# A change to a kernel

A Trainium2 kernel in raw Bass. Each change is traced through the code before it is run; then its result is given, and at the end why.

## The inputs

From the reference program:

~~~python
D_MODEL = 1024
BATCH = 1
SEQ = 2048
DEPTH = 2
DEC_BATCH = 8
DEC_SEQ = 4
PAST_LEN = 4096
PAGE_SIZE = 128
HEAD_DIM = 128
H_A = 4
H_B = 4
H_C = 4
H_D = 4
W_A = H_A * HEAD_DIM
W_B = H_B * HEAD_DIM
W_C = H_C * HEAD_DIM
W_D = H_D * HEAD_DIM
CONV_W = 4
CHUNK = 64
Q_BLOCK = 128
D_BRANCHES = ((128, 1), (512, 4), (2048, 16))
D_WIN_MAX = 2048
RET_DECAY_EXP0 = 5.0
ALIBI_MAX_BIAS = 8.0
FORGET_BIAS_INIT = 3.0
EPS = 1e-6
N_EVEN = (DEPTH + 1) // 2
N_ODD = DEPTH // 2
EVEN_SPLITS = (W_A, W_A, W_A, W_A, H_A, H_A, W_B, W_B, W_B, W_B)
ODD_SPLITS = (W_C, W_C, W_C, W_C, H_C, W_D, W_D, W_D, W_D)
EVEN_IN = 4 * W_A + 2 * H_A + 4 * W_B
ODD_IN = 4 * W_C + H_C + 4 * W_D
kernel_name = 'hybrid_deltanet_retention_fox_dilated_step'
F32 = jnp.float32
~~~

The reference program's inputs, by name, type and shape:

~~~text
x_prompt: float32 [1, 2048, 1024]
x_sample: float32 [8, 4, 1024]
cache_fox_k: float32 [320, 1, 128, 4, 128]
cache_fox_v: float32 [320, 1, 128, 4, 128]
cache_fox_logf: float32 [320, 1, 128, 4]
page_table: int32 [8, 32]
cache_win_k: float32 [1, 8, 2048, 4, 128]
cache_win_v: float32 [1, 8, 2048, 4, 128]
state_delta: float32 [1, 8, 4, 128, 128]
state_delta_conv: float32 [1, 8, 3, 1536]
state_ret: float32 [1, 8, 4, 128, 128]
norm_even: float32 [1, 1024]
w_in_even: float32 [1, 1024, 4104]
conv_w: float32 [1, 4, 1536]
a_log: float32 [1, 4]
dt_bias: float32 [1, 4]
a_norm: float32 [1, 128]
b_norm: float32 [1, 512]
w_out_even: float32 [1, 1024, 1024]
norm_odd: float32 [1, 1024]
w_in_odd: float32 [1, 1024, 4100]
c_q_norm: float32 [1, 128]
c_k_norm: float32 [1, 128]
f_bias: float32 [1, 4]
d_q_norm: float32 [1, 128]
d_k_norm: float32 [1, 128]
w_out_odd: float32 [1, 1024, 1024]
~~~

## The kernel

This version passes the check below. Parts that the changes do not touch are left out, as marked.

~~~python
from contextlib import ExitStack
import numpy as np
import concourse.bass as bass
from concourse import mybir
from concourse.alu_op_type import AluOpType as ALU
F32 = mybir.dt.float32
I32 = mybir.dt.int32
ACT = mybir.ActivationFunctionType
X = mybir.AxisListType.X
P = 128
D_MODEL = 1024
KT = D_MODEL // P
T = 2048
TILES = T // P
B = 8
L = 4
TS = B * L
NT = T + TS
CH = 416
NC = NT // CH
H = 4
HD = H * P
G = 4
PAGE = 128
NPG = 32
NPHYS = 320
WBUF = 2048
WT = 7
EPS = 1e-6
BIG = 1e30
SCALE = P ** -0.5
EVEN_OFF = {"A": (0, 512, 1024, 1536), "B": (2056, 2568, 3080, 3592)}
# ... lines 33 to 39 stand in the diff
    lower = i[:, None] > i[None, :]
    c = {
        "ident": np.eye(P), "ones": np.ones((P, P)),
        "not_lower": np.where(lower, 0, BIG), "not_causal": np.where(lower, BIG, 0),
        "diag16": i[:, None] // 16 == i[None, :] // 16,
    }
    for s in (16, 32, 64):
        c[f"under{2 * s}"] = (i[:, None] // (2 * s) == i[None, :] // (2 * s)) & (i[:, None] // s > i[None, :] // s)
# ... lines 48 to 57 left out
    c["s_cols"] = np.broadcast_to((s[None, :] // L == np.arange(B)[:, None]).reshape(1, -1), (P, B * TS))
    c["s_rows"] = pad(s[:, None] // L == np.arange(B)[None, :])
    r = np.arange(4 * H)
    c["head_cols"] = pad((r[:, None] // L == np.arange(HD)[None, :] // P))
# ... lines 62 to 67 left out
    def bias(d, h):
# ... lines 69 to 78 left out
    names, cols, at = {}, [], 0
# ... lines 80 to 89 left out
    for h in range(H):
# ... lines 91 to 95 left out
        ds = s[None, :] - s[:, None]
# ... lines 97 to 113 left out
def clear(nc, sems):
    with nc.Block() as block:
        @block.gpsimd
        def _(pool):
            for s in sems[0::5]:
                pool.sem_clear(s)
        @block.vector
        def _(dve):
            for s in sems[1::5]:
                dve.sem_clear(s)
        @block.scalar
        def _(act):
            for s in sems[2::5]:
                act.sem_clear(s)
        @block.sync
        def _(sp):
            for s in sems[3::5]:
                sp.sem_clear(s)
        @block.tensor
        def _(pe):
            for s in sems[4::5]:
                pe.sem_clear(s)
class Chip:
    pass
def load_tokens(nc, k, io):
    with ExitStack() as c:
        sem = lambda n: c.enter_context(nc.semaphore(n))
        const_loaded, vec_loaded = sem("const_loaded"), sem("vec_loaded")
# ... lines 142 to 147 stand in the diff
        vectors = [(k.g_even, io.norm_even[0].rearrange("(k p) -> p k", p=P)),
                   (k.g_odd, io.norm_odd[0].rearrange("(k p) -> p k", p=P)),
                   (k.b_norm, io.b_norm[0].rearrange("(k p) -> p k", p=P)),
                   (k.vec[:, 0:1], io.a_norm[0].unsqueeze(1)), (k.vec[:, 1:2], io.c_q_norm[0].unsqueeze(1)),
                   (k.vec[:, 2:3], io.c_k_norm[0].unsqueeze(1)), (k.vec[:, 3:4], io.d_q_norm[0].unsqueeze(1)),
                   (k.vec[:, 4:5], io.d_k_norm[0].unsqueeze(1)),
                   (k.small[32:36, 0:1], io.a_log[0].unsqueeze(1)), (k.small[32:36, 1:2], io.dt_bias[0].unsqueeze(1)),
# ... lines 155 to 157 left out
        def _(sp):
            sp.dma_start(k.pack, io.c_pack).then_inc(const_loaded, 16)
            sp.dma_start(conv_rows[0:24, :], io.state_delta_conv[0].rearrange("b r c -> (b r) c")).then_inc(rows_loaded, 16)
            sp.dma_start(conv_rows[24:28, :], io.conv_w[0]).then_inc(rows_loaded, 16)
            for t in range(TILES + 1):
                if t >= 2:
                    sp.wait_ge(x_turned, 2 * (t - 1))
                src = io.x_prompt[0, t * P:(t + 1) * P, :] if t < TILES else io.x_sample.rearrange("b l d -> (b l) d")
                n = P if t < TILES else TS
                sp.dma_start(xrow[0:n, t % 2, :], src).then_inc(x_loaded[t % 2], 16)
# ... lines 168 to 173 stand in the diff
            pe.wait_ge(rows_loaded, 32)
            for j in range(12):
                last = pe.transpose(k.ps[2][:, j * 28:(j + 1) * 28], conv_rows[:, j * P:(j + 1) * P], k.c("ident")[0:28, 0:28])
            last.then_inc(rows_turned, 1)
            for t in range(TILES + 1):
                n = P if t < TILES else TS
                pe.wait_ge(x_loaded[t % 2], 16 * (t // 2 + 1))
                for half, copied in ((0, left_copied), (1, right_copied)):
# ... lines 182 to 187 left out
                    last.then_inc(x_turned, 1)
        @block.vector
        def _(dve):
            dve.wait_ge(rows_turned, 1)
            dve.tensor_copy(k.conv_cols.rearrange("p a b -> p (a b)"), k.ps[2][:, 0:336]).then_inc(rows_copied, 1)
            for t in range(TILES + 1):
                n = P if t < TILES else TS
                dve.wait_ge(x_turned, 2 * t + 1)
                dve.tensor_copy(k.xT[:, 0:4, t * P:t * P + n],
                                k.ps[0].rearrange("p (j n) -> p j n", j=4)[:, :, 0:n]).then_inc(left_copied, 1)
        @block.scalar
        def _(act):
            for t in range(TILES + 1):
                n = P if t < TILES else TS
# ... lines 202 to 208 stand in the diff
        squared, summed, logged, rooted = sem("squared"), sem("summed"), sem("logged"), sem("rooted")
        sq = c.enter_context(nc.sbuf_tensor(f"sq_{layer}", [P, 2, NT], F32))
        block = c.enter_context(nc.Block())
        @block.scalar
        def _(act):
            for j in range(KT):
                if j >= 2:
                    act.wait_ge(summed, j - 1)
                act.activation(sq[:, j % 2, :], k.xT[:, j, :], ACT.Square).then_inc(squared, 1)
            act.wait_ge(summed, KT)
            for n in range(NC):
                act.activation(sq[:, 0, n * CH:(n + 1) * CH], k.ps[n][:, 0:CH], ACT.Ln, bias=k.eps,
                               scale=1.0 / D_MODEL).then_inc(logged, 1)
            act.wait_ge(logged, NC)
            act.activation(k.rstd[:, :], sq[:, 0, :], ACT.Exp, scale=-0.5).then_inc(rooted, 1)
        @block.tensor
        def _(pe):
            for j in range(KT):
                pe.wait_ge(squared, j + 1)
                for n in range(NC):
                    last = pe.matmul(k.ps[n][:, 0:CH], k.c("ones"), sq[:, j % 2, n * CH:(n + 1) * CH],
                                     start=(j == 0), stop=(j == KT - 1))
                last.then_inc(summed, 1)
    clear(nc, [squared, summed, logged, rooted])
def row_gates_even(nc, k, io):
    with ExitStack() as c:
        sem = lambda n: c.enter_context(nc.semaphore(n))
        w_loaded, w_zero, w_scaled = sem("gw_loaded"), sem("gw_zero"), sem("gw_scaled")
        row_ready, row_taken = sem("row_ready"), sem("row_taken")
        a_step, d_step = sem("gate_act"), sem("gate_dve")
        turned, cols_ready, stored = sem("gates_turned"), sem("gate_cols"), sem("g_stored")
# ... lines 240 to 244 left out
        block = c.enter_context(nc.Block())
        HI = slice(32, 36)
        @block.sync
        def _(sp):
            sp.wait_ge(w_zero, 1)
            wv = io.w_in_even[0].rearrange("(k p) c -> p k c", p=P)
            sp.dma_start(w[:, :, 0:4], wv[:, :, 2048:2052]).then_inc(w_loaded, 16)
            sp.dma_start(w[:, :, 32:36], wv[:, :, 2052:2056]).then_inc(w_loaded, 16)
            sp.dma_start(reset[HI, :], io.c_reset.broadcast_to([4, NT])).then_inc(w_loaded, 16)
            sp.wait_ge(d_step, 6)
            sp.dma_start(io.scr_g, rows[HI, :]).then_inc(stored, 16)
            sp.wait_ge(stored, 16)
        @block.vector
        def _(dve):
            dve.memset(w[:, :, :], 0.0).then_inc(w_zero, 1)
            dve.wait_ge(w_loaded, 48)
            dve.tensor_tensor(w[:, :, :], w[:, :, :], repeat(k.g_even, 2, 36), ALU.mult).then_inc(w_scaled, 1)
# ... lines 262 to 266 left out
            dve.tensor_scalar(rows[0:4, :], tmp[0:4, :], 0.5, 0.5, ALU.mult, ALU.add).then_inc(d_step, 1)
            dve.tensor_scalar(tmp2[HI, :], rows[HI, :], k.small[HI, 1:2], 0.0, ALU.add, ALU.max).then_inc(d_step, 1)
            dve.wait_ge(a_step, 4)
            dve.wait_ge(d_step, 2)
            dve.tensor_tensor(tmp2[HI, :], tmp2[HI, :], tmp[HI, :], ALU.add).then_inc(d_step, 1)
# ... lines 272 to 276 left out
            dve.tensor_tensor_scan(rows[HI, :], reset[HI, :], tmp2[HI, :], 0.0, ALU.mult, ALU.add).then_inc(d_step, 1)
# ... lines 278 to 285 left out
        def _(act):
            act.wait_ge(row_taken, NC)
            act.activation(tmp[0:4, :], rows[0:4, :], ACT.Tanh, scale=0.5).then_inc(a_step, 1)
            act.activation(tmp[HI, :], rows[HI, :], ACT.Abs, bias=k.small[HI, 1:2]).then_inc(a_step, 1)
            act.wait_ge(a_step, 2)
            act.activation(tmp[HI, :], tmp[HI, :], ACT.Exp, scale=-1.0).then_inc(a_step, 1)
            act.wait_ge(a_step, 3)
            act.activation(tmp[HI, :], tmp[HI, :], ACT.Ln, bias=k.one[HI, :]).then_inc(a_step, 1)
            act.activation(k.small[HI, 3:4], k.small[HI, 0:1], ACT.Exp).then_inc(a_step, 1)
        @block.tensor
        def _(pe):
            pe.wait_ge(w_scaled, 1)
            for n in range(NC):
                if n >= 2:
                    pe.wait_ge(row_taken, n - 1)
                for j in range(KT):
                    last = pe.matmul(k.ps[n % 2][0:36, 0:CH], w[:, j, :], k.xT[:, j, n * CH:(n + 1) * CH],
                                     start=(j == 0), stop=(j == KT - 1))
                last.then_inc(row_ready, 1)
            pe.wait_ge(d_step, 6)
            for half in range(2):
                pe.matmul(k.ps[2 + half][:, 0:324], k.c("ones"), k.zero[:, 0:324], start=True, stop=True)
                for t in range(9 * half, 17 if half else 9):
                    m = P if t < TILES else TS
                    a = 36 * (t - 9 * half)
# ... lines 311 to 344 stand in the diff
            pe.wait_ge(proj_taken, at - 1)
        for j in range(KT):
            last = pe.matmul(k.ps[at % 2][:, 0:CH], k.w[:, j, m * P:(m + 1) * P],
                             k.xT[:, j, n * CH:(n + 1) * CH], start=(j == 0), stop=(j == KT - 1))
        last.then_inc(proj_ready, 1)
    def vector(dve, at):
        m, n = ORDER[at // NC], at % NC
        dve.wait_ge(proj_ready, at + 1)
        for out, a, b in dst(m, n):
            r = k.rstd[:, n * CH + a:n * CH + b]
# ... lines 355 to 360 left out
    return [w_loaded, w_scaled, proj_ready, proj_taken], next_sync, next_pool, tensor, vector
ORDER = (3, 0, 1, 2)
PROJ = 4 * NC
SUMS = 2
def feature_sums(pe, k, src):
    for n in range(NC):
        last = pe.matmul(k.ps[SUMS + n][:, 0:CH], k.c("ones"), src[:, n * CH:(n + 1) * CH], start=True, stop=True)
    return last
class Order:
    def __init__(self, eng, sem):
        self.eng, self.sem, self.n = eng, sem, 0
    def after(self, ins):
        ins.then_inc(self.sem, 1)
        self.n += 1
        self.eng.wait_ge(self.sem, self.n)
def head_A(nc, k, io, h):
    with ExitStack() as c:
        sbuf = lambda n, s: c.enter_context(nc.sbuf_tensor(n, s, F32))[:]
        sem = lambda n: c.enter_context(nc.semaphore(n))
# ... lines 380 to 382 left out
        Kb, DT, A, N, NTr, N2, N2T, N4 = [grp[:, i, :] for i in range(8)]
# ... lines 384 to 392 left out
        sq = raw[:, 1, 0:NT]
        O = raw[:, 0, 0:NT]
# ... lines 395 to 407 left out
        s = {n: sem(n) for n in names}
        block = c.enter_context(nc.Block())
# ... lines 410 to 413 left out
        def _(sp):
            sp.dma_start(g_row, io.scr_g[bass.ds(h, 1), :].broadcast_to([P, NT])).then_inc(s["g_loaded"], 16)
            sp.wait_ge(s["conv_out"], 1)
            for m in range(3):
                col = bass.ds(h * P + m * HD, P)
                sp.dma_start(io.out_delta_conv_prompt[0, 0, :, col], convr[0:3, m * P:(m + 1) * P]).then_inc(s["out_stored"], 16)
# ... lines 420 to 422 left out
            sp.dma_start(S0, io.state_delta[0, :, bass.ds(h, 1), :, :].rearrange("b o k v -> k (b o) v")).then_inc(s["s_loaded"], 16)
            sp.wait_ge(s["s_kept"], TILES)
            sp.dma_start(io.out_delta_prompt[0, 0, bass.ds(h, 1)].rearrange("o k v -> (o k) v"), S[:, TILES % 2, :]).then_inc(s["out_stored"], 16)
            sp.wait_ge(s["sn_kept"], 1)
            sp.dma_start(io.out_delta_sample[0, :, bass.ds(h, 1), :, :].rearrange("b o k v -> k (b o) v"), S0).then_inc(s["out_stored"], 16)
# ... lines 428 to 430 left out
            sp.dma_start(io.scr_o[bass.ds(h, 1)].rearrange("o p n -> (o p) n"), O).then_inc(s["out_stored"], 16)
            sp.wait_ge(s["out_stored"], 16 * 9)
        @block.gpsimd
        def _(pool):
            p_pool(pool)
        @block.tensor
        def _(pe):
# ... lines 438 to 442 left out
            for at in range(PROJ):
# ... lines 444 to 446 left out
                if at == 13 or at == 18:
                    m = 0 if at == 13 else 1
                    pe.wait_ge(s["sq_done"], m + 1)
                    if m:
                        pe.wait_ge(s["ln_done"], NC)
# ... lines 452 to 475 left out
            for gi, (t0, ng, w) in enumerate(groups):
# ... lines 477 to 493 left out
                def turn(bank, src):
# ... lines 495 to 498 left out
                    last.then_inc(s["rows_turned"], 1)
# ... lines 500 to 738 left out
        def _(act):
            a = Order(act, s["act_order"])
            for b in (h, h + H):
                for dst, src in ((io.out_win_k_sample, io.cache_win_k), (io.out_win_v_sample, io.cache_win_v)):
                    act.dma_start(dst[0, bass.ds(b, 1), 0:WBUF - L].rearrange("b (g r) h d -> (b g) (r h d)", g=28),
                                  src[0, bass.ds(b, 1), L:WBUF].rearrange("b (g r) h d -> (b g) (r h d)", g=28)).then_inc(k.windows_shifted, 16)
            act.wait_ge(w_sems[3], NC)
            act.activation(Q[:, 3, :], Q[:, 3, :], ACT.Silu).then_inc(s["gate_done"], 1)
            for m in range(2):
# ... lines 748 to 750 left out
                act.activation(squares[m], Q[:, m, :], ACT.Square).then_inc(s["sq_done"], 1)
                act.wait_ge(s["ss_done"], m + 1)
                for n in range(NC):
                    act.activation(squares[m][:, n * CH:(n + 1) * CH], k.ps[SUMS + n][:, 0:CH], ACT.Ln, bias=k.eps).then_inc(s["ln_done"], 1)
                act.wait_ge(s["ln_done"], (m + 1) * NC)
                act.activation(squares[m], squares[m], ACT.Exp, scale=-0.5).then_inc(s["root_done"], 1)
                if m == 0:
# ... lines 758 to 760 left out
                    act.activation(hcol[:, 2, :], hcol[:, 1, :], ACT.Exp).then_inc(s["exp_out"], 1)
            act.wait_ge(s["conv_done"], 3)
            act.activation(Q[:, 2, :], Q[:, 2, :], ACT.Silu).then_inc(s["silu_done"], 1)
            for gi, (t0, ng, w) in enumerate(groups):
                act.wait_ge(s["exp_in"], 2 * gi + 1)
                act.activation(X1[0:w, 0:ng * w], X1[0:w, 0:ng * w], ACT.Exp, scale=-1.0).then_inc(s["exp_out"], 1)
                act.wait_ge(s["exp_in"], 2 * gi + 2)
                act.activation(DT[0:w, 0:ng * w], DT[0:w, 0:ng * w], ACT.Exp).then_inc(s["exp_out"], 1)
                act.activation(g_exp[:, 0:ng * w], g_row[:, t0:t0 + ng * w], ACT.Exp).then_inc(s["exp_out"], 1)
# ... lines 770 to 782 left out
            act.activation(sq, sq, ACT.Exp, scale=-0.5).then_inc(s["post_root"], 1)
    clear(nc, w_sems + list(s.values()))
def head_B(nc, k, io, h):
    with ExitStack() as c:
        sbuf = lambda n, s: c.enter_context(nc.sbuf_tensor(n, s, F32))[:]
        sem = lambda n: c.enter_context(nc.semaphore(n))
# ... lines 789 to 793 left out
        sq, O, mean = sbuf("sqB", [P, NT]), sbuf("OB", [P, NT]), k.qd
# ... lines 795 to 802 left out
        s = {n: sem(n) for n in names}
        block = c.enter_context(nc.Block())
        groups = [(g * G * P, G, P) for g in range(TILES // G)] + [(T, 1, TS)]
        @block.sync
        def _(sp):
            sp.dma_start(ret, io.c_ret[bass.ds(h, 1)].rearrange("o p n -> (o p) n")).then_inc(s["ret_loaded"], 16)
            sp.dma_start(R0, io.state_ret[0, :, bass.ds(h, 1), :, :].rearrange("b o k v -> k (b o) v")).then_inc(s["r0_loaded"], 16)
            sp.wait_ge(w_sems[2], 4 * NC)
            p_sync(sp)
            sp.wait_ge(s["r_kept"], TILES)
            sp.dma_start(io.out_ret_prompt[0, 0, bass.ds(h, 1)].rearrange("o k v -> (o k) v"), R[:, TILES % 2, :]).then_inc(s["stored_b"], 16)
            sp.wait_ge(s["rn_kept"], 1)
            sp.dma_start(io.out_ret_sample[0, :, bass.ds(h, 1), :, :].rearrange("b o k v -> k (b o) v"), R0).then_inc(s["stored_b"], 16)
            sp.wait_ge(s["post_b"], 1)
            sp.dma_start(io.scr_o[bass.ds(h + H, 1)].rearrange("o p n -> (o p) n"), O).then_inc(s["stored_b"], 16)
            sp.wait_ge(s["stored_b"], 16 * 3)
        @block.gpsimd
        def _(pool):
            p_pool(pool)
        @block.tensor
        def _(pe):
# ... lines 824 to 870 left out
            feature_sums(pe, k, sq).then_inc(s["var_out"], 1)
        @block.vector
        def _(dve):
# ... lines 874 to 878 left out
            dve.wait_ge(w_sems[3], 2 * NC)
# ... lines 880 to 886 left out
            for gi, (t0, ng, w) in enumerate(groups):
                Ktl, V, PT = [buf[:, gi % 2, i, :] for i in range(3)]
                dve.wait_ge(s["turned_b"], gi + 1)
                if w == P:
# ... lines 891 to 896 left out
                    for i in range(ng):
# ... lines 898 to 901 left out
                        dve.scalar_tensor_tensor(R[:, (tile + 1) % 2, :], R[:, tile % 2, :], ret[:, 257:258], k.ps[tile % 2][:, 0:P],
                                                 ALU.mult, ALU.add).then_inc(s["r_kept"], 1)
# ... lines 904 to 915 left out
            for n in range(NC):
                a, b = n * CH, (n + 1) * CH
                last = dve.scalar_tensor_tensor(O[:, a:b], k.ps[SUMS + n][:, 0:CH], -1.0 / P, O[:, a:b], ALU.mult, ALU.add)
            d.after(last)
            dve.tensor_tensor(sq, O, O, ALU.mult).then_inc(s["var_in"], 1)
            dve.wait_ge(s["root_b"], 1)
            d.after(dve.scalar_tensor_tensor(O, O, bn, sq, ALU.mult, ALU.mult))
# ... lines 923 to 925 left out
        def _(act):
            a = Order(act, s["act_b"])
            act.wait_ge(w_sems[3], NC)
            act.activation(Q[:, 3, :], Q[:, 3, :], ACT.Silu).then_inc(s["gate_b"], 1)
            tile = 0
            for gi, (t0, ng, w) in enumerate(groups):
                for i in range(ng):
                    act.wait_ge(s["o_made"], tile + 1)
                    act.copy(O[:, t0 + i * w:t0 + (i + 1) * w], k.ps[6 + tile % 2][:, 0:w]).then_inc(s["o_kept_b"], 1)
                    tile += 1
            act.wait_ge(s["var_out"], 1)
            for n in range(NC):
                last = act.activation(sq[:, n * CH:(n + 1) * CH], k.ps[SUMS + n][:, 0:CH], ACT.Ln, bias=k.eps, scale=1.0 / P)
            a.after(last)
            act.activation(sq, sq, ACT.Exp, scale=-0.5).then_inc(s["root_b"], 1)
    clear(nc, w_sems + list(s.values()))
def output_projection(nc, k, io, layer):
    with ExitStack() as c:
# ... lines 944 to 982 stand in the diff
        w_loaded, w_scaled = sem("fw_loaded"), sem("fw_scaled")
        row_ready, row_taken = sem("f_row_ready"), sem("f_row_taken")
        a_step, d_step = sem("f_act"), sem("f_dve")
        turned, cols_ready, stored = sem("f_turned"), sem("f_cols"), sem("f_stored")
        w = c.enter_context(nc.sbuf_tensor("fw", [P, KT, 4], F32))
        rows = c.enter_context(nc.sbuf_tensor("frows", [4, NT], F32))
        tmp = c.enter_context(nc.sbuf_tensor("ftmp", [4, NT], F32))
        one = c.enter_context(nc.sbuf_tensor("fones", [4, T], F32))
        block = c.enter_context(nc.Block())
        @block.sync
        def _(sp):
            sp.dma_start(w[:, :, :], io.w_in_odd[0].rearrange("(k p) c -> p k c", p=P)[:, :, 2048:2052]).then_inc(w_loaded, 16)
            sp.wait_ge(d_step, 4)
            sp.dma_start(io.scr_f, tmp[:, 0:T]).then_inc(stored, 16)
            sp.wait_ge(cols_ready, 1)
            sp.dma_start(io.out_fox_logf_prompt[0, 0].rearrange("(t p) h -> p t h", p=P), k.logf_cols[:, 0:TILES, :]).then_inc(stored, 16)
            sp.dma_start(io.out_fox_logf_sample.rearrange("b o l h -> (b o l) h"), k.logf_cols[0:TS, TILES, :]).then_inc(stored, 16)
            sp.wait_ge(stored, 48)
        @block.vector
        def _(dve):
            dve.memset(one[:, :], 1.0)
            dve.wait_ge(w_loaded, 16)
            dve.tensor_tensor(w[:, :, :], w[:, :, :], repeat(k.g_odd, 2, 4), ALU.mult).then_inc(w_scaled, 1)
            for n in range(NC):
# ... lines 1007 to 1010 left out
            dve.tensor_scalar(rows[:, :], rows[:, :], k.small[0:4, 2:3], 0.0, ALU.add, ALU.min).then_inc(d_step, 1)
# ... lines 1012 to 1014 left out
            dve.tensor_tensor_scan(tmp[:, 0:T], one[:, :], rows[:, 0:T], 0.0, ALU.mult, ALU.add).then_inc(d_step, 1)
# ... lines 1016 to 1020 left out
        def _(act):
            act.wait_ge(row_taken, NC)
            act.activation(tmp[:, :], rows[:, :], ACT.Abs, bias=k.small[0:4, 2:3]).then_inc(a_step, 1)
            act.wait_ge(a_step, 1)
            act.activation(tmp[:, :], tmp[:, :], ACT.Exp, scale=-1.0).then_inc(a_step, 1)
            act.wait_ge(a_step, 2)
            act.activation(tmp[:, :], tmp[:, :], ACT.Ln, bias=k.one[0:4, :]).then_inc(a_step, 1)
        @block.tensor
        def _(pe):
            pe.wait_ge(w_scaled, 1)
            for n in range(NC):
                if n >= 2:
                    pe.wait_ge(row_taken, n - 1)
                for j in range(KT):
                    last = pe.matmul(k.ps[n % 2][0:4, 0:CH], w[:, j, :], k.xT[:, j, n * CH:(n + 1) * CH],
                                     start=(j == 0), stop=(j == KT - 1))
                last.then_inc(row_ready, 1)
            pe.wait_ge(d_step, 2)
            pe.matmul(k.ps[2][:, 0:68], k.c("ones"), k.zero[:, 0:68], start=True, stop=True)
            for t in range(TILES + 1):
                m = P if t < TILES else TS
                last = pe.transpose(k.ps[2][0:m, 4 * t:4 * t + 4], rows[:, t * P:t * P + m], k.c("ident")[0:4, 0:4])
            last.then_inc(turned, 1)
    clear(nc, [w_loaded, w_scaled, row_ready, row_taken, a_step, d_step, turned, cols_ready, stored])
def head_attention(nc, k, io, h, branch):
    with ExitStack() as c:
        sbuf = lambda n, s: c.enter_context(nc.sbuf_tensor(f"{n}{branch}", s, F32))[:]
        sem = lambda n: c.enter_context(nc.semaphore(f"{n}_{branch}"))
        fox = branch == "C"
        ktok, vtok = sbuf("ktok", [P, TILES + 1, P]), sbuf("vtok", [P, TILES + 1, P])
        bias = sbuf("bias", [P, T])
# ... lines 1052 to 1056 left out
        sq = sc[:, 0:2, :].rearrange("p a n -> p (a n)")[:, 0:NT]
        O = k.qd
# ... lines 1059 to 1068 left out
        s = {n: sem(n) for n in names}
        block = c.enter_context(nc.Block())
# ... lines 1071 to 1080 left out
        def _(sp):
            src = io.scr_f[bass.ds(h, 1), :].broadcast_to([P, T]) if fox else io.c_window[bass.ds(h, 1)].rearrange("o p n -> (o p) n")
            sp.dma_start(bias, src).then_inc(s["bias_loaded"], 16)
            sp.wait_ge(w_sems[2], 4 * NC)
# ... lines 1085 to 1087 left out
            for dst, ap in ((kout, ktok), (vout, vtok)):
                sp.dma_start(dst[:, bass.ds(h, 1), :].rearrange("(t p) o d -> p t (o d)", p=P), ap[:, 0:TILES, :]).then_inc(s["stored"], 16)
            if fox:
                for dst, ap in ((ks, ktok), (vs, vtok)):
                    sp.dma_start(dst[:, bass.ds(h, 1), :].rearrange("t o d -> t (o d)"), ap[0:TS, TILES, :]).then_inc(s["stored"], 16)
            else:
                for dst, ap in ((io.out_win_k_sample, ktok), (io.out_win_v_sample, vtok)):
                    for b in range(B):
                        sp.dma_start(dst[0, b, WBUF - L:WBUF, bass.ds(h, 1), :].rearrange("l o d -> l (o d)"), ap[b * L:(b + 1) * L, TILES, :]).then_inc(s["stored"], 16)
            sp.wait_ge(s["o_done"], TILES)
            sp.dma_start(io.scr_o[bass.ds(h + (0 if fox else H), 1)].rearrange("o p n -> (o p) n")[:, 0:T], O[:, 0:T]).then_inc(s["stored"], 16)
            sp.wait_ge(s["stored"], 16 * (2 + (2 if fox else 2 * B) + 1))
        @block.gpsimd
        def _(pool):
            p_pool(pool)
        @block.tensor
        def _(pe):
            for at in range(PROJ):
                p_tensor(pe, at)
                if at == 11 or at == 16:
                    m = 0 if at == 11 else 1
                    pe.wait_ge(s["sq_done"], m + 1)
                    if m:
                        pe.wait_ge(s["ln_done"], NC)
# ... lines 1112 to 1263 left out
def sample_new_scores(nc, k, io):
    with ExitStack() as c:
        sem = lambda n: c.enter_context(nc.semaphore(n))
        prefix, dot, negated, centred = sem("new_prefix"), sem("new_dot"), sem("new_negated"), sem("new_centred")
        col = c.enter_context(nc.sbuf_tensor("newcol", [TS, H], F32))[:]
        block = c.enter_context(nc.Block())
        @block.tensor
        def _(pe):
            pe.matmul(k.ps[0][0:TS, 0:H], k.c("s_prefix")[0:TS, :], k.logf_cols[0:TS, TILES, :], start=True, stop=True).then_inc(prefix, 1)
            for f, keep in enumerate((k.foxs, k.wins)):
                for hh in range(H):
                    last = pe.matmul(k.ps[1 + f][0:TS, hh * TS:(hh + 1) * TS], keep[:, 1, hh, :], keep[:, 0, hh, :], start=True, stop=True)
                last.then_inc(dot, 1)
        @block.vector
        def _(dve):
            dve.memset(k.sc_all[:, :, :], -BIG)
            dve.memset(k.qpad[:, :, :, :], 0.0)
            dve.wait_ge(prefix, 1)
            dve.tensor_scalar(col, k.ps[0][0:TS, 0:H], -1.0, None, ALU.mult).then_inc(negated, 1)
            dve.wait_ge(dot, 2)
            dve.wait_ge(negated, 1)
            dve.tensor_tensor(k.snew[:, 0], k.ps[1][0:TS, 0:P].rearrange("p (h t) -> p h t", h=H), repeat(col, 2, TS), ALU.add).then_inc(centred, 1)
            dve.wait_ge(centred, 1)
            dve.tensor_tensor(k.snew[:, 0], k.snew[:, 0], repeat(k.c("s_bias")[0:TS, :], 1, H), ALU.add)
            dve.tensor_tensor(k.snew[:, 1], k.ps[2][0:TS, 0:P].rearrange("p (h t) -> p h t", h=H),
                              k.c("s_window")[0:TS, :].rearrange("p (h t) -> p h t", h=H), ALU.add)
    clear(nc, [prefix, dot, negated, centred])
def sample_attention(nc, k, io, b):
    with ExitStack() as c:
        sbuf = lambda n, s: c.enter_context(nc.sbuf_tensor(n, s, F32))[:]
        sem = lambda n: c.enter_context(nc.semaphore(n))
# ... lines 1295 to 1316 left out
        block = c.enter_context(nc.Block())
# ... lines 1318 to 1334 left out
        def _(sp):
            for p in range(ITEMS):
                if p >= RING:
                    sp.wait_ge(s["k_turned"], p - RING + 1)
                if p < NPG:
                    page = page_of(sp, p)
                    sp.dma_start(kring[:, p % RING, :], kf[bass.ds(page, 1)].rearrange("o t c -> (o t) c")).then_inc(k_loaded[p % RING], 16)
                    sp.dma_start(lfp[p:p + 1, :], lf[bass.ds(page, 1), :]).then_inc(s["lf_loaded"], 16)
                else:
                    sp.dma_start(kring[:, p % RING, :], window_tile(kw, p - NPG)).then_inc(k_loaded[p % RING], 16)
        @block.tensor
        def _(pe):
# ... lines 1347 to 1388 left out
            for p in range(ITEMS):
# ... lines 1390 to 1399 left out
                if p == NPG + 4:
                    pe.wait_ge(s["later_ready"], 1)
                    pe.matmul(k.ps[7][:, 0:P], k.c("later"), lft, start=True, stop=False)
                    pe.matmul(k.ps[7][:, 0:P], k.c("ones"), later, start=False, stop=True).then_inc(s["fbias_made"], 1)
# ... lines 1404 to 1432 left out
        def _(dve):
# ... lines 1434 to 1459 left out
            def sums(f):
                dve.wait_ge(s["exp_done"], f + 1)
                dve.tensor_reduce(sm[:, f, :], pr[:, parts[f], :].rearrange("p n g -> p g n"), X, ALU.add).then_inc(s["sums_ready"], 1)
# ... lines 1463 to 1485 left out
        def _(act):
# ... lines 1487 to 1492 left out
            def values(p):
                if p < NPG:
                    act.dma_start(vslot[p], vf[bass.ds(page_of(act, p), 1)].rearrange("o t c -> (o t) c")).then_inc(v_loaded[p // VG], 16)
# ... lines 1496 to 1507 left out
            for f in range(2):
                act.wait_ge(s["shifted"], f + 1)
                act.activation(pr[:, parts[f], :], pr[:, parts[f], :], ACT.Exp).then_inc(s["exp_done"], 1)
    clear(nc, k_loaded + v_loaded + list(s.values()))
def store_sample_heads(nc, k, io):
    with nc.semaphore("sample_stored") as stored:
        with nc.Block() as block:
            @block.sync
            def _(sp):
                sp.dma_start(io.scr_o[:, :, T:NT].rearrange("k p n -> p k n"), k.osample).then_inc(stored, 16)
                sp.wait_ge(stored, 16)
        clear(nc, [stored])
def write_tokens(nc, k, io):
    with ExitStack() as c:
        sem = lambda n: c.enter_context(nc.semaphore(n))
        turned, left, right, stored = sem("y_turned"), sem("y_left"), sem("y_right"), [sem("y_stored0"), sem("y_stored1")]
        row = c.enter_context(nc.sbuf_tensor("yrow", [P, 2, D_MODEL], F32))
        block = c.enter_context(nc.Block())
        @block.tensor
        def _(pe):
            for t in range(TILES + 1):
                n = P if t < TILES else TS
                for half, taken in ((0, left), (1, right)):
                    if t >= 2:
                        pe.wait_ge(taken, t - 1)
                    for j in range(4):
                        last = pe.transpose(k.ps[half + 2 * (t % 2)][0:n, j * P:(j + 1) * P], k.xT[:, 4 * half + j, t * P:t * P + n], k.c("ident"))
                    last.then_inc(turned, 1)
        @block.vector
        def _(dve):
            for t in range(TILES + 1):
                n = P if t < TILES else TS
                dve.wait_ge(turned, 2 * t + 1)
                if t >= 2:
                    dve.wait_ge(stored[t % 2], 16 * (t // 2))
                dve.tensor_copy(row[0:n, t % 2, 0:512], k.ps[2 * (t % 2)][0:n, :]).then_inc(left, 1)
        @block.scalar
        def _(act):
            for t in range(TILES + 1):
                n = P if t < TILES else TS
                act.wait_ge(turned, 2 * t + 2)
                if t >= 2:
                    act.wait_ge(stored[t % 2], 16 * (t // 2))
                act.copy(row[0:n, t % 2, 512:1024], k.ps[1 + 2 * (t % 2)][0:n, :]).then_inc(right, 1)
        @block.sync
        def _(sp):
            for t in range(TILES + 1):
                n = P if t < TILES else TS
                sp.wait_ge(left, t + 1)
                sp.wait_ge(right, t + 1)
                dst = io.out_y_prompt[0, t * P:t * P + n, :] if t < TILES else io.out_y_sample.rearrange("b l d -> (b l) d")
                sp.dma_start(dst, row[0:n, t % 2, :]).then_inc(stored[t % 2], 16)
            sp.wait_ge(stored[0], 16 * 9)
            sp.wait_ge(stored[1], 16 * 8)
def build(nc, io, const_names, stop=99):
    with ExitStack() as c:
# ... lines 1564 to 1566 left out
        k.xT, k.rstd = sb("xT", [P, KT, NT]), sb("rstd", [P, NT])
        k.pack = sb("pack", [P, width])
        k.c = lambda n: k.pack[:, const_names[n][0]:const_names[n][0] + const_names[n][1]]
        k.big = sb("big", [P, 4 * NT + KT * 4 * P + NT])
        k.qkvz = k.big[:, 0:4 * NT].rearrange("p (m n) -> p m n", m=4)
        k.w = k.big[:, 4 * NT:4 * NT + KT * 4 * P].rearrange("p (k n) -> p k n", k=KT)
        k.qd = k.big[:, 4 * NT + KT * 4 * P:]
        k.conv_cols, k.cw_head = sb("conv_cols", [P, 12, 28]), sb("cw_head", [P, 3, 4])
        k.gate_cols, k.logf_cols = sb("gate_cols", [P, 2, H, TILES + 1]), sb("logf_cols", [P, TILES + 1, H])
        k.g_even, k.g_odd, k.b_norm = sb("g_even", [P, KT]), sb("g_odd", [P, KT]), sb("b_norm", [P, H])
        k.vec, k.small, k.pages = sb("vec", [P, 5]), sb("small", [36, 4]), sb("pages", [1, B * NPG], I32)
        k.eps, k.one, k.zero = sb("eps", [P, 1]), sb("one", [P, 1]), sb("zero", [P, 324])
        k.ps4 = c.enter_context(nc.psum_tensor("ps0123", [P, 4 * 512], F32))[:]
        k.ps = [k.ps4[:, i * 512:(i + 1) * 512] for i in range(4)]
        k.ps += [c.enter_context(nc.psum_tensor(f"ps{i}", [P, 512], F32))[:] for i in range(4, 8)]
        with nc.semaphore("windows_shifted") as windows_shifted:
            k.windows_shifted = windows_shifted
            with nc.Block() as block:
                @block.vector
                def _(dve):
                    dve.memset(k.eps, EPS)
                    dve.memset(k.one, 1.0)
                    dve.memset(k.zero, 0.0)
                    dve.memset(k.small, 0.0)
            with nc.allow_non_contiguous_dma(reason="a few thousand single words, once"):
                load_tokens(nc, k, io)
# ... lines 1593 to 1618 stand in the diff
                k.qpad = sb("qpad", [P, 2, H, 4 * H])
                k.sc_all = sb("sc_all", [P, NPG + 1 + WT + 1, 4 * H])
                sample_new_scores(nc, k, io)
                with nc.Fori(0, B) as b:
                    sample_attention(nc, k, io, b)
                store_sample_heads(nc, k, io)
                output_projection(nc, k, io, 1)
            if stop > 3:
                write_tokens(nc, k, io)
            with nc.Block() as block:
                @block.sync
                def _(sp):
                    sp.wait_ge(windows_shifted, 16 * 2 * B)
# ... lines 1632 to 1634 left out
_OUTS = [("y_prompt", (1, T, D_MODEL)), ("y_sample", (B, L, D_MODEL)),
         ("fox_k_prompt", (1, 1, T, H, P)), ("fox_v_prompt", (1, 1, T, H, P)), ("fox_logf_prompt", (1, 1, T, H)),
         ("fox_k_sample", (B, 1, L, H, P)), ("fox_v_sample", (B, 1, L, H, P)), ("fox_logf_sample", (B, 1, L, H)),
         ("win_k_prompt", (1, 1, T, H, P)), ("win_v_prompt", (1, 1, T, H, P)),
         ("win_k_sample", (1, B, WBUF, H, P)), ("win_v_sample", (1, B, WBUF, H, P)),
         ("delta_prompt", (1, 1, H, P, P)), ("delta_conv_prompt", (1, 1, 3, 3 * HD)),
         ("delta_sample", (1, B, H, P, P)), ("delta_conv_sample", (1, B, 3, 3 * HD)),
         ("ret_prompt", (1, 1, H, P, P)), ("ret_sample", (1, B, H, P, P))]
# ... lines 1643 to 1686 left out
        self.scr_o = t["scr_o"]
# ... lines 1688 to 1696 left out
def declare(nc, inputs):
# ... lines 1698 to 1701 left out
    for n, a in given.items():
        arrays[f"in_{n}"] = a
        tensors[n] = nc.dram_tensor(f"in_{n}", a.shape, mybir.dt.from_np(a.dtype), kind="ExternalInput").ap()
    for n, shape in _OUTS:
        tensors[f"out_{n}"] = nc.dram_tensor(f"out_{n}", shape, F32, kind="ExternalOutput").ap()
    tensors["scr_g"] = nc.dram_tensor("scr_g", (H, NT), F32).ap()
    tensors["scr_f"] = nc.dram_tensor("scr_f", (H, T), F32).ap()
    tensors["scr_o"] = nc.dram_tensor("scr_o", (2 * H, P, NT), F32).ap()
# ... lines 1710 to 1714 left out
    io, arrays, names = declare(nc, inputs)
# ... lines 1716 to 1718 left out
~~~

## The check

Each version is built for the chip and then run in the instruction-level simulator with its race detector on. The run must end, and the outputs must be finite and agree with the reference within bounds. A version can fail by a data race, a semaphore race, a deadlock, NaN or inf, wrong values, a read of memory that it has not written, or a refusal by the build. The simulator fills memory that was never written with NaN and refuses most reads of bytes that still belong to an earlier tile.

## Change 1, to the kernel above

~~~diff
--- before.py
+++ after.py
@@ -33,7 +33,7 @@
 ODD_OFF = {"C": (0, 512, 1024, 1536), "D": (2052, 2564, 3076, 3588)}
 EVEN_IN = 4104
 ODD_IN = 4100
-WMAX = 2048
+NEXT = {"A": EVEN_OFF["B"][0] - EVEN_OFF["A"][0], "C": ODD_OFF["D"][0] - ODD_OFF["C"][0]}
 def shape_constants():
     i = np.arange(P)
     f = np.float32
@@ -142,6 +142,8 @@
         x_loaded = [sem("x_loaded0"), sem("x_loaded1")]
         rows_loaded, rows_turned, rows_copied = sem("rows_loaded"), sem("rows_turned"), sem("rows_copied")
         x_turned, left_copied, right_copied = sem("x_turned"), sem("left_copied"), sem("right_copied")
+        w_loaded, w_scaled = sem("w_loaded_first"), sem("w_scaled_first")
+        load_weights, scale_weights = head_weights(k, io, "A", 0, w_loaded, w_scaled)
         xrow = c.enter_context(nc.sbuf_tensor("xrow", [P, 2, D_MODEL], F32))
         conv_rows = c.enter_context(nc.sbuf_tensor("conv_rows", [28, 3 * HD], F32))
         block = c.enter_context(nc.Block())
@@ -168,6 +170,11 @@
             for dst, src in vectors:
                 sp.dma_start(dst, src).then_inc(vec_loaded, 16)
             sp.wait_ge(vec_loaded, 16 * len(vectors))
+            load_weights(sp)
+        @block.gpsimd
+        def _(pool):
+            pool.wait_ge(vec_loaded, 16 * len(vectors))
+            scale_weights(pool)
         @block.tensor
         def _(pe):
             pe.wait_ge(const_loaded, 16)
@@ -202,7 +209,7 @@
                 act.wait_ge(x_turned, 2 * t + 2)
                 act.copy(k.xT[:, 4:8, t * P:t * P + n],
                          k.ps[1].rearrange("p (j n) -> p j n", j=4)[:, :, 0:n]).then_inc(right_copied, 1)
-    clear(nc, [const_loaded, vec_loaded, *x_loaded, rows_loaded, rows_turned, rows_copied, x_turned, left_copied, right_copied])
+    clear(nc, [const_loaded, vec_loaded, *x_loaded, rows_loaded, rows_turned, rows_copied, x_turned, left_copied, right_copied, w_loaded, w_scaled])
 def token_norms(nc, k, layer):
     with ExitStack() as c:
         sem = lambda n: c.enter_context(nc.semaphore(f"{n}_{layer}"))
@@ -311,34 +318,27 @@
                     last = pe.transpose(k.ps[2 + half][0:m, a:a + 36], rows[:, t * P:t * P + m], k.c("ident")[0:36, 0:36])
                 last.then_inc(turned, 1)
     clear(nc, [w_loaded, w_zero, w_scaled, row_ready, row_taken, a_step, d_step, turned, cols_ready, stored])
-def head_weights(k, io, branch, h, w_loaded, w_scaled):
+def head_weights(k, io, branch, col, w_loaded, w_scaled):
     layer = 0 if branch in EVEN_OFF else 1
     wv = (io.w_in_even if layer == 0 else io.w_in_odd)[0].rearrange("(k p) c -> p k c", p=P)
     offs = (EVEN_OFF if layer == 0 else ODD_OFF)[branch]
     gain = k.g_even if layer == 0 else k.g_odd
     def sync(sp):
         for m in range(4):
-            sp.dma_start(k.w[:, :, m * P:(m + 1) * P], wv[:, :, bass.ds(h * P + offs[m], P)]).then_inc(w_loaded, 16)
+            sp.dma_start(k.w[:, :, m * P:(m + 1) * P], wv[:, :, bass.ds(col + offs[m], P)]).then_inc(w_loaded, 16)
     def gpsimd(pool):
         pool.wait_ge(w_loaded, 64)
         pool.tensor_tensor(k.w[:, :, :], k.w[:, :, :], repeat(gain, 2, 4 * P), ALU.mult).then_inc(w_scaled, 1)
         pool.wait_ge(w_scaled, 1)
     return sync, gpsimd
-def first_weights(nc, k, io, branch):
-    with nc.semaphore(f"w_loaded_{branch}0") as w_loaded, nc.semaphore(f"w_scaled_{branch}0") as w_scaled:
-        load, scale = head_weights(k, io, branch, 0, w_loaded, w_scaled)
-        with nc.Block() as block:
-            @block.sync
-            def _(sp):
-                load(sp)
-            @block.gpsimd
-            def _(pool):
-                scale(pool)
-        clear(nc, [w_loaded, w_scaled])
 def project_head(nc, k, io, c, branch, h, dst):
     sem = lambda n: c.enter_context(nc.semaphore(f"{n}_{branch}"))
     w_loaded, w_scaled, proj_ready, proj_taken = sem("w_loaded"), sem("w_scaled"), sem("proj_ready"), sem("proj_taken")
-    next_sync, next_pool = head_weights(k, io, branch, (h + 1) % H, w_loaded, w_scaled)
+    if branch in NEXT:
+        col = (h + 1) * P + (h + 1) // H * (NEXT[branch] - HD)
+    else:
+        col = (h + 1) % H * P
+    next_sync, next_pool = head_weights(k, io, branch, col, w_loaded, w_scaled)
     def tensor(pe, at):
         m, n = ORDER[at // NC], at % NC
         if at >= 2:
@@ -944,39 +944,89 @@
         sem = lambda n: c.enter_context(nc.semaphore(f"{n}_{layer}"))
         wout = c.enter_context(nc.sbuf_tensor(f"wout{layer}", [P, KT, D_MODEL], F32))[:]
         o = k.big[:, 0:2 * KT * CH].rearrange("p (s k n) -> p s k n", s=2, k=KT)
-        wo_loaded, o_loaded = sem("wo_loaded"), [sem("o_loaded0"), sem("o_loaded1")]
+        wo_loaded, o_loaded = [sem(f"wo_loaded{m}") for m in range(KT)], [sem("o_loaded0"), sem("o_loaded1")]
+        w_loaded, w_scaled = sem("w_loaded_next"), sem("w_scaled_next")
+        load_weights, scale_weights = head_weights(k, io, "C", 0, w_loaded, w_scaled)
         y_made, y_added = sem("y_made"), sem("y_added")
+        sq_made, sq_added, sq_summed, logged = sem("sq_made"), sem("sq_added"), sem("sq_summed"), sem("logged")
+        sq, total = [c.enter_context(nc.sbuf_tensor(f"{n}{layer}", [P, w, CH], F32))[:] for n, w in (("osq", 2), ("ototal", NC))]
         block = c.enter_context(nc.Block())
         w = io.w_out_even[0] if layer == 0 else io.w_out_odd[0]
         @block.sync
         def _(sp):
-            sp.dma_start(wout, w.rearrange("(k p) n -> p k n", p=P)).then_inc(wo_loaded, 16)
-            for n in range(NC):
-                if n >= 2:
-                    sp.wait_ge(y_made, (n - 1) * KT)
-                sp.dma_start(o[:, n % 2], io.scr_o[:, :, n * CH:(n + 1) * CH].rearrange("k p n -> p k n")).then_inc(o_loaded[n % 2], 16)
+            for m in range(KT):
+                sp.dma_start(wout[:, :, m * P:(m + 1) * P], w.rearrange("(k p) n -> p k n", p=P)[:, :, m * P:(m + 1) * P]).then_inc(wo_loaded[m], 16)
+            if layer == 0:
+                load_weights(sp)
+        @block.gpsimd
+        def _(pool):
+            if layer == 0:
+                scale_weights(pool)
         @block.tensor
         def _(pe):
-            pe.wait_ge(wo_loaded, 16)
+            def sum_squares(n):
+                pe.wait_ge(sq_added, (n + 1) * KT)
+                if n >= 2:
+                    pe.wait_ge(logged, n - 1)
+                pe.matmul(k.ps[4 + n % 2][:, 0:CH], k.c("ones"), total[:, n, :], start=True, stop=True).then_inc(sq_summed, 1)
             for n in range(NC):
                 pe.wait_ge(o_loaded[n % 2], 16 * (n // 2 + 1))
                 for m in range(KT):
                     at = n * KT + m
+                    if n == 0:
+                        pe.wait_ge(wo_loaded[m], 16)
                     if at >= 4:
                         pe.wait_ge(y_added, at - 3)
                     for j in range(KT):
                         last = pe.matmul(k.ps[at % 4][:, 0:CH], wout[:, j, m * P:(m + 1) * P], o[:, n % 2, j, :],
                                          start=(j == 0), stop=(j == KT - 1))
                     last.then_inc(y_made, 1)
+                    if layer == 0 and n and m == 2:
+                        sum_squares(n - 1)
+            if layer == 0:
+                sum_squares(NC - 1)
         @block.vector
         def _(dve):
+            def add_square(at):
+                n, m = divmod(at, KT)
+                dve.wait_ge(sq_made, at + 1)
+                if m == 0:
+                    dve.tensor_copy(total[:, n, :], sq[:, at % 2, :]).then_inc(sq_added, 1)
+                else:
+                    dve.wait_ge(sq_added, at)
+                    dve.tensor_tensor(total[:, n, :], total[:, n, :], sq[:, at % 2, :], ALU.add).then_inc(sq_added, 1)
             for n in range(NC):
                 for m in range(KT):
                     at = n * KT + m
                     dve.wait_ge(y_made, at + 1)
                     x = k.xT[:, m, n * CH:(n + 1) * CH]
                     dve.tensor_tensor(x, x, k.ps[at % 4][:, 0:CH], ALU.add).then_inc(y_added, 1)
-    clear(nc, [wo_loaded, *o_loaded, y_made, y_added])
+                    if layer == 0 and at:
+                        add_square(at - 1)
+            if layer == 0:
+                add_square(NC * KT - 1)
+        @block.scalar
+        def _(act):
+            for n in range(NC):
+                act.dma_start(o[:, n % 2], io.scr_o[:, :, n * CH:(n + 1) * CH].rearrange("k p n -> p k n")).then_inc(o_loaded[n % 2], 16) if n < 2 else None
+            for n in range(NC):
+                for m in range(KT):
+                    at = n * KT + m
+                    if layer == 0:
+                        act.wait_ge(y_added, at + 1)
+                        if at >= 2:
+                            act.wait_ge(sq_added, at - 1)
+                        act.activation(sq[:, at % 2, :], k.xT[:, m, n * CH:(n + 1) * CH], ACT.Square).then_inc(sq_made, 1)
+                if n + 2 < NC:
+                    act.wait_ge(y_made, (n + 1) * KT)
+                    act.dma_start(o[:, n % 2], io.scr_o[:, :, (n + 2) * CH:(n + 3) * CH].rearrange("k p n -> p k n")).then_inc(o_loaded[n % 2], 16)
+            if layer == 0:
+                for n in range(NC):
+                    act.wait_ge(sq_summed, n + 1)
+                    act.activation(total[:, n, :], k.ps[4 + n % 2][:, 0:CH], ACT.Ln, bias=k.eps, scale=1.0 / D_MODEL).then_inc(logged, 1)
+                act.wait_ge(logged, NC)
+                act.activation(k.rstd, total.rearrange("p n c -> p (n c)"), ACT.Exp, scale=-0.5).then_inc(logged, 1)
+    clear(nc, [*wo_loaded, *o_loaded, y_made, y_added, w_loaded, w_scaled, sq_made, sq_added, sq_summed, logged])
 def row_gates_odd(nc, k, io):
     with ExitStack() as c:
         sem = lambda n: c.enter_context(nc.semaphore(n))
@@ -1593,26 +1643,21 @@
             token_norms(nc, k, 0)
             row_gates_even(nc, k, io)
             if stop > 1:
-                first_weights(nc, k, io, "A")
                 with nc.Fori(0, H) as h:
                     head_A(nc, k, io, h)
             if stop > 2:
-                first_weights(nc, k, io, "B")
                 with nc.Fori(0, H) as h:
                     head_B(nc, k, io, h)
             if stop > 3:
                 output_projection(nc, k, io, 0)
-                token_norms(nc, k, 1)
                 row_gates_odd(nc, k, io)
                 k.foxs, k.wins = sb("foxs", [P, 3, H, TS]), sb("wins", [P, 3, H, TS])
                 k.foxv, k.winv = sb("foxv", [TS, H, P]), sb("winv", [TS, H, P])
                 k.snew, k.osample = sb("snew", [TS, 2, H, TS]), sb("osample", [P, 2 * H, TS])
             if stop > 4:
-                first_weights(nc, k, io, "C")
                 with nc.Fori(0, H) as h:
                     head_attention(nc, k, io, h, "C")
             if stop > 5:
-                first_weights(nc, k, io, "D")
                 with nc.Fori(0, H) as h:
                     head_attention(nc, k, io, h, "D")
             if stop > 6:
~~~

### Trace

1. Hunks in order.
 - Constants: `WMAX` is dropped and `NEXT = {"A": 2056, "C": 2052}` is added.
 - `load_tokens`: two new semaphores; SP issues the first A weights into `k.w`, and Pool scales them.
 - `clear` in `load_tokens` gains both semaphores.
 - `head_weights` takes a column `col`; `first_weights` goes; `project_head` computes `col` from `h`.
 - `output_projection`: `wout` is loaded in 8 pieces, the `o` loads move to ACT's queue, the C weights are prefetched into `k.w`, and a fused norm uses `sq` [P,2,416], `total` [P,5,416], PSUM banks 4 and 5, and `sq_made`, `sq_added`, `sq_summed`, `logged`.
 - `build`: the four `first_weights` calls and `token_norms(nc, k, 1)` are removed.

2. First weights in `load_tokens`. SP runs `sp.wait_ge(vec_loaded, 16 * len(vectors))` and then four DMAs of 16 each. Pool waits for the same `vec_loaded` count, so `k.g_even` has landed; then `pool.wait_ge(w_loaded, 64)` needs all four, and 4×16 = 64. The Trainium skill's DMA page says that only the full count means the data has landed, and the full count is what is awaited. Pool then waits for `w_scaled` itself, so the multiply ends inside the block and `clear` comes later. Does anything printed between here and head A write `k.w`? `token_norms` uses its own `sq_{layer}`. The buffers of `row_gates_even` are in left-out lines 240 to 244, so nothing is claimed about them.

3. The column formula. For A with h=0, `col` is 128 + 0 = 128. With h=2 it is 384. With h=3 it is 512 + 1·(2056−512) = 2056, and adding A's offsets 0, 512, 1024, 1536 gives 2056, 2568, 3080, 3592, which is B's row of `EVEN_OFF`. For C with h=3 it is 512 + (2052−512) = 2052, which gives 2052, 2564, 3076, 3588, D's row. The largest end is 2056+1536+128 = 3720, under 4104. B and D keep the wrap-around, and their last load is dead data. A and B share `g_even`, C and D share `g_odd`, so the gain is right too. The removed `first_weights` blocks held only their own waits, and their bytes now have these writers.

4. C weights during `output_projection(…, 0)`. Does `k.w` overlap `o`? `o` covers words 0 to 2·8·416 = 6656 of `k.big`; `k.w` begins at 4·2080 = 8320. They are disjoint. `head_weights(k, io, "C", 0, …)` reads `w_in_odd` and `k.g_odd`, and `k.g_odd` was loaded in `load_tokens`. Pool waits for 64 and then for its own `w_scaled`. For layer 1 both calls are skipped by `if layer == 0`.

5. The `o` ring on ACT. Loads 0 and 1 go out first. Load n+2 follows `act.wait_ge(y_made, (n + 1) * KT)`, so slot n%2 has been read by all eight groups of n. PE waits `o_loaded[n % 2]` for 16·(n//2+1): 16, 16, 32, 32, 48. The load for n=2 on slot 0 starts only after the load for n=0 was awaited, so no two loads in flight share a semaphore. The pieces of `wout` have one semaphore each, awaited at n=0. This part holds.

6. The square ring between ACT and DVE. ACT at `at` waits `y_added >= at+1` and, from at=2, `sq_added >= at-1`; the reader of `sq[:, at % 2, :]` two trips back was `add_square(at-2)`, which raises `sq_added` to at−1. That matches. DVE's `add_square(at)` waits `sq_made >= at+1` and, for m>0, `sq_added >= at`, so the read-modify-write of `total[:, n, :]` is ordered by a semaphore. First trips: DVE adds y(0), then y(1), then square 0; ACT squares 0 after y_added 1. No cycle appears among these two alone.

7. PE's `sum_squares`. NT = 2080 and CH = 416, so NC = 5. It is called after m == 2 of n = 1, 2, 3, 4 with arguments 0, 1, 2, 3, and with 4 after the loop. Its first wait, `sq_added >= (n+1)*KT`, at call 0 is 8: `add_square(7)` follows y(8) on DVE, and y(8) needs `y_made` 9, issued at n=1 m=0. PE has issued at=10 by then, so 8 is reachable. Call 1 needs 16, reachable the same way at n=2 m=2. Neither of these two calls waits on `logged`.

8. Call 2, at n=3, m=2 (at = 26). `if n >= 2: pe.wait_ge(logged, n - 1)` asks for logged >= 1, because bank 4 is to be reused. Who increments `logged`? Only ACT, at `act.activation(total[:, n, :], k.ps[4 + n % 2][:, 0:CH], ACT.Ln, …).then_inc(logged, 1)`. Where does that stand? It is after ACT's whole `for n in range(NC): for m in range(KT)` loop of squares, not inside it. So ACT must first finish squares 0 to 39, and square 39 waits `y_added >= 40`.

9. Can `y_added` reach 40 while PE stands at that wait? PE has issued groups at = 0 to 26, so `y_made` ends at 27. DVE adds y(26), making `y_added` 27, does `add_square(25)`, and then waits `y_made >= 28`. ACT squares at=26 (`y_added >= 27`, `sq_added >= 25`, both true) and then waits `y_added >= 28` for at=27. DVE waits on PE, ACT waits on DVE, and PE waits on ACT's `logged`. Each engine's stream is in order, and the PSUM page gives ScalarE and VectorE queues as strict FIFO, so ACT cannot move its Ln ahead of the waiting square. SP and Pool have only the weight work and raise none of these semaphores. The cycle is closed on every schedule.

10. Could anything release it? `logged` begins at 0: `token_norms` clears its own, and this one is cleared only at the end of the block. The `sq_added >= 24` wait of call 2 is satisfied (`add_square(23)` ran after y(24)), so the blocked wait is exactly `logged`. Layer 1 never calls `sum_squares`, but layer 0 is met first.

11. Remaining places. Bank use: y in banks 0 to 3, sums in 4 and 5, so no clash. Operands: the Squares read SBUF, and Ln reads PSUM into SBUF, all legal. `total` is fully written before `sum_squares` reads it. Added space is 3328 + 8320 = 11648 bytes per partition; the sum cannot be formed because the width of `pack` is not printed.

12. Weighing. The weight prefetch, the column arithmetic and both rings hold. The certain fault is the three-way wait among PE, DVE and ACT at n=3, m=2 of the layer 0 output projection. No printed line shows an earlier fault. The forecast is that the run stops there in a deadlock.

Verdict before the run: it deadlocks (chance of passing: 3 in 100).

### Result

The version deadlocked.

~~~text
DeadlockException: Deadlock detected!
simulate(): machine quiescent with 41 timeline(s) still parked — deadlock:
  core 0 I-3561: parked on SemWait { wait: SyncWait { sync_type: semaphore, id: 211, ant_name: Some("logged_0"), wait_mode: sem_ge_imm, wait_value: Some(1), wait_reg: None }, receive_overhead_ns: 29 }
  core 0 I-3817: parked on SemWait { wait: SyncWait { sync_type: semaphore, id: 206, ant_name: Some("y_made_0"), wait_mode: sem_ge_imm, wait_value: Some(28), wait_reg: None }, receive_overhead_ns: 7 }
  core 0 I-3973: parked on SemWait { wait: SyncWait { sync_type: semaphore, id: 207, ant_name: Some("y_added_0"), wait_mode: sem_ge_imm, wait_value: Some(28), wait_reg: None }, receive_overhead_ns: 4 }
[cut]
~~~

## Trying a fix

Steps 8 and 9 found this fault: `logged_0` at 1, `y_made_0` at 28 and `y_added_0` at 28 are the PE, DVE and ACT waits of that cycle. A repair can free call 2 of `logged`; four sum banks postpone reuse until call 4, after the loop.

~~~diff
--- before.py
+++ after.py
@@ -967,7 +967,7 @@
             def sum_squares(n):
                 pe.wait_ge(sq_added, (n + 1) * KT)
-                if n >= 2:
-                    pe.wait_ge(logged, n - 1)
-                pe.matmul(k.ps[4 + n % 2][:, 0:CH], k.c("ones"), total[:, n, :], start=True, stop=True).then_inc(sq_summed, 1)
+                if n >= 4:
+                    pe.wait_ge(logged, n - 3)
+                pe.matmul(k.ps[4 + n % 4][:, 0:CH], k.c("ones"), total[:, n, :], start=True, stop=True).then_inc(sq_summed, 1)
             for n in range(NC):
                 pe.wait_ge(o_loaded[n % 2], 16 * (n // 2 + 1))
@@ -1024,5 +1024,5 @@
                 for n in range(NC):
                     act.wait_ge(sq_summed, n + 1)
-                    act.activation(total[:, n, :], k.ps[4 + n % 2][:, 0:CH], ACT.Ln, bias=k.eps, scale=1.0 / D_MODEL).then_inc(logged, 1)
+                    act.activation(total[:, n, :], k.ps[4 + n % 4][:, 0:CH], ACT.Ln, bias=k.eps, scale=1.0 / D_MODEL).then_inc(logged, 1)
                 act.wait_ge(logged, NC)
                 act.activation(k.rstd, total.rearrange("p n c -> p (n c)"), ACT.Exp, scale=-0.5).then_inc(logged, 1)
~~~

Sums 0 to 3 take banks 4 to 7, which nothing else printed in this block uses, so no call inside the loop waits on `logged`. Call 4 waits for `logged` at 1; all 40 `y_made` increments are issued by then, so ACT can finish its squares and run the first Ln. No SBUF is added. The remaining risk is a value fault hidden by the deadlock, such as a left-out buffer over `k.w`. Chance of passing: 86 in 100.

The patched version passed the check.

The run confirms that four sum banks cure the cycle; the patched version was not run on a chip. The fused norm and its overlap stay; the price is banks 6 and 7 during this block. The forecast's "a left-out buffer over `k.w`" was a guess at left-out lines that the pass does not bear out. The two edits were run only together.

## Why change 1 failed

The deciding rule is in the code: an increment placed later in an engine's stream than a wait that depends on it can never come. In the kernel before the change the squares ran in the separate `token_norms` block, where each chunk's sum had its own bank, `k.ps[n]`, and PE never waited on `logged`.

A chip (not run) would hang too: the Trainium skill's hang page lists unsatisfiable semaphore waits as a cause.

The trace in hindsight. The forecast was right, by the real cause; steps 8 and 9 decided it. Two details are false without harm to the forecast. Step 8 gives the Ln as the only increment of `logged`, but the Exp behind it raises `logged` too, later still. Step 3 gives 3720 as the largest end, which is the end of the hand-over from A to B: B's own loads reach 384+3592+128 = 4104, which is `EVEN_IN` and so still in bounds.

Step 2 left open the buffers of `row_gates_even`, which stand in left-out lines, and step 11 left the space total open because the width of `pack` is not printed. The result settles the space, since the build produced a program that ran. The patched version keeps the weight prefetch, the column formula and the `o` ring of steps 2 to 5 and passed the check, which settles those doubts for the simulator only.

To carry over. When a separate pass is fused into a pipelined loop, find for each wait inside the loop where its increment stands in the other engine's stream. An increment after that engine's whole loop cannot serve a wait that the loop itself depends on.
